# A change to a kernel

A Trainium2 kernel in Tile. Each change is traced through the code before it is run; then its result is given, and at the end why.

## The inputs

From the reference program:

~~~python
D_MODEL = 1024
BATCH = 1
SEQ = 2048
DEPTH = 1
MIX_WIDTH = D_MODEL
HEAD_DIM = 64
RWKV_WIDTH = MIX_WIDTH // 2
ATTN_WIDTH = MIX_WIDTH - RWKV_WIDTH
RWKV_HEADS = RWKV_WIDTH // HEAD_DIM
ATTN_HEADS = ATTN_WIDTH // HEAD_DIM
DECAY_LORA = 64
AAA_LORA = 64
GATE_LORA = 128
DILATED_PAIRS = ((128, 1), (512, 4), (2048, 16))
ATTN_BLOCK = 128
D_FF = -(-8 * D_MODEL // (3 * 256)) * 256
NORM_EPS = 1e-6
GN_EPS = 64e-5
RWKV_SHIFT_COLS = 3 * RWKV_WIDTH + DECAY_LORA + AAA_LORA + GATE_LORA
IN_COLS = RWKV_SHIFT_COLS + 3 * ATTN_WIDTH
kernel_name = 'hybrid_rwkv7_dilated_attn'
_first_inputs = setup_inputs
_narrow_inputs = setup_inputs
~~~

The reference program's inputs, by name, type and shape:

~~~text
x: float32 [1, 2048, 1024]
mix_norm_g: float32 [1, 1024]
w_in: float32 [1, 1024, 3328]
mu_shift: float32 [1, 1792]
decay_w0: float32 [1, 512]
decay_w2: float32 [1, 64, 512]
iclr_a0: float32 [1, 512]
iclr_a2: float32 [1, 64, 512]
gate_g2: float32 [1, 128, 512]
k_k: float32 [1, 512]
k_a: float32 [1, 512]
r_k: float32 [1, 8, 64]
ln_x_w: float32 [1, 512]
ln_x_b: float32 [1, 512]
attn_out_g: float32 [1, 512]
w_out: float32 [1, 1024, 1024]
ffn_norm_g: float32 [1, 1024]
w_gate: float32 [1, 1024, 2816]
w_up: float32 [1, 1024, 2816]
w_down: float32 [1, 2816, 1024]
final_norm_g: float32 [1024]
~~~

## The kernel

This version passes the check below. Parts that the changes do not touch are left out, as marked.

~~~python
import math
from contextlib import ExitStack
import concourse.bass as bass
import concourse.tile as tile
from concourse import mybir
from concourse.masks import make_identity
from concourse._compat import with_exitstack
F32 = mybir.dt.float32
F32R = mybir.dt.float32r
BF16 = mybir.dt.bfloat16
AF = mybir.ActivationFunctionType
ALU = mybir.AluOpType
AX = mybir.AxisListType
PSUM = bass.MemoryType.PSUM
DRAM = bass.MemoryType.DRAM
P = 128
S = 2048
D = 1024
KT = D // P
W = 512
HEADS = 8
HD = 64
TB = 512
NB = S // TB
CH = 64
NCH = TB // CH
NT = TB // P
NPAIR = W // P
D_FF = 2816
FT = D_FF // P
EPS = 1e-6
GN_EPS = 64e-5
LOGC = -0.5 * math.exp(-0.5)
SHIFT_TILES = 14
BR = ((128, 1), (512, 4), (2048, 16))
NEG = -1.0e30
def f32(ap):
    return ap.bitcast(F32)
# ... lines 39 to 64 left out
    nblocks=NB,
    dbg=None,
):
    nc = tc.nc
    dbg = dbg or {}
    ctx.enter_context(tc.manual_schedule(engines={mybir.EngineType.PE}))
    x2 = x[0]
    out2 = out[0]
    w_in2 = w_in[0]
    def dump(name, ap, idx=None):
        if name in dbg:
            dst = dbg[name] if idx is None else dbg[name][idx]
            nc.sync.dma_start(out=dst, in_=ap)
    dram = ctx.enter_context(tc.tile_pool(name="dram", bufs=1, space=DRAM))
    qT = dram.tile([W, S], F32, name="qT")
    kT = dram.tile([W, S], F32, name="kT")
    vN = dram.tile([S, HEADS, HD + 1], F32, name="vN")
    yA = dram.tile([S, W], F32, name="yA")
    cst = ctx.enter_context(tc.tile_pool(name="cst", bufs=1))
    ident = cst.tile([P, P], F32, name="ident")
    make_identity(nc, ident)
    neg_half = cst.tile([P, 16], F32, name="neg_half")
    nc.gpsimd.memset(neg_half, -0.5)
    amask = cst.tile([P, 2 * P], BF16, name="amask")
    mask4 = cst.tile([P, P // 4, 4], BF16, name="mask4")
    def build_masks():
        res = cst.tile([P, 4], F32, name="res")
        nc.vector.tensor_reduce(out=res, in_=ident.rearrange("p (a c) -> p c a", c=4), axis=AX.X, op=ALU.max)
        nc.vector.tensor_scalar(out=res, in0=res, scalar1=-1.0, scalar2=-NEG, op0=ALU.add, op1=ALU.mult)
        nc.vector.tensor_copy(out=mask4, in_=res.unsqueeze(1).to_broadcast([P, P // 4, 4]))
        nc.gpsimd.memset(amask, 0.0)
        m4 = mask4.rearrange("p a c -> p (a c)")
        for m, sign in ((amask[:, 0:P], 1), (amask[:, P:], -1), (m4, -1)):
            nc.gpsimd.affine_select(
                out=m, in_=m, pattern=[[sign, P]], base=0, channel_multiplier=-sign,
                compare_op=ALU.is_ge, fill=NEG,
            )
    rows = (
        ("mu", mu_shift[0], SHIFT_TILES),
        ("w0", decay_w0[0], NPAIR),
        ("a0", iclr_a0[0], NPAIR),
        ("kk", k_k[0], NPAIR),
        ("ka", k_a[0], NPAIR),
        ("rk", r_k[0].rearrange("h d -> (h d)"), NPAIR),
        ("mg", mix_norm_g[0], KT),
        ("fg", ffn_norm_g[0], KT),
    )
    nrow = sum(n for _, _, n in rows)
    vec = cst.tile([P, nrow], F32, name="vec")
    col = {}
    at_ = 0
    for name, _, n in rows:
        col[name] = vec[:, at_ : at_ + n]
        at_ += n
    pin = tc.keep_in_program_order
    def rms_inv(pool, ss, scale, eps, who):
        n = ss.shape[-1]
        t = pool.tile([P, n], F32, name=f"{who}_t", bufs=2)
        nc.vector.tensor_scalar(out=t, in0=ss, scalar1=scale, scalar2=eps, op0=ALU.mult, op1=ALU.add)
        r = pool.tile([P, n], F32, name=f"{who}_r", bufs=2)
        nc.gpsimd.tensor_tensor(out=r, in0=t, in1=neg_half[:, :n], op=ALU.pow)
        return r
    def drive(dense, messy, done=(), hand_over=False, rest=True):
        debt = 0.0
        for req in messy:
            if isinstance(req, tuple):
                while req not in done:
                    next(dense)
                debt = 0.0
                continue
            debt += req
            while debt > 0:
                cost = next(dense, None)
                if cost is None:
                    if hand_over:
                        return
                    debt = 0.0
                    break
                debt -= cost
        if rest:
            for _ in dense:
                pass
    class Weights:
        def __init__(self, pool, srcs, raw_bufs, bufs):
            self.pool, self.srcs, self.raw_bufs, self.bufs = pool, srcs, raw_bufs, bufs
            self.raw, self.ready, self.loaded, self.split = [], [], 0, 0
        def load(self):
            if self.loaded < len(self.srcs):
                src = self.srcs[self.loaded]
                raw = self.pool.tile([P] + list(src.shape[1:]), F32, name="wraw", tag="wraw", bufs=self.raw_bufs)
                nc.sync.dma_start(out=raw, in_=src)
                self.raw.append(raw)
                self.loaded += 1
        def halve(self):
            if self.split < len(self.srcs):
                while self.loaded <= self.split:
                    self.load()
                raw = self.raw.pop(0)
                hi = self.pool.tile(list(raw.shape), F32R, name="whi", tag="whi", bufs=self.bufs)
                nc.scalar.copy(out=hi, in_=raw)
                lo = self.pool.tile(list(raw.shape), F32R, name="wlo", tag="wlo", bufs=self.bufs)
                nc.vector.tensor_tensor(out=lo, in0=raw, in1=f32(hi), op=ALU.subtract)
                self.ready.append((hi, lo))
                self.split += 1
                while self.loaded < self.split + self.raw_bufs - 1 and self.loaded < len(self.srcs):
                    self.load()
        def take(self):
            while len(self.ready) < self.bufs - 1 and self.split < len(self.srcs):
                self.halve()
            return self.ready.pop(0)
    def three(ps, lhs, rhs, first, last):
        nc.tensor.matmul(ps, lhsT=lhs[0], rhs=rhs[0], start=first, stop=False)
        nc.tensor.matmul(ps, lhsT=lhs[0], rhs=rhs[1], start=False, stop=False)
        nc.tensor.matmul(ps, lhsT=lhs[1], rhs=rhs[0], start=False, stop=last)
    STEP = 0.65
    A_TAIL, A_START, A_FIRST, A_REST, HOLD = 0.5, 0.6, 1.1, 2.0, 1.0
    rwkv_ctx, proj_ctx = ExitStack(), ExitStack()
    chp = rwkv_ctx.enter_context(tc.tile_pool(name="chp", bufs=1, side="right"))
    ps_c = rwkv_ctx.enter_context(tc.tile_pool(name="ps_c", bufs=2, space=PSUM, side="right"))
    ps_y = rwkv_ctx.enter_context(tc.tile_pool(name="ps_y", bufs=1, space=PSUM, side="right"))
    sp = proj_ctx.enter_context(tc.tile_pool(name="sp", bufs=1))
    ps_d = proj_ctx.enter_context(tc.tile_pool(name="ps_d", bufs=2, space=PSUM))
    ps_t = proj_ctx.enter_context(tc.tile_pool(name="ps_t", bufs=2, space=PSUM))
    mgb = sp.tile([P, D], F32, name="mgb")
    nc.scalar.dma_start(out=mgb, in_=mix_norm_g[0:1].to_broadcast([P, D]))
    ones64 = chp.tile([P, CH], F32, name="ones64")
    maskS = chp.tile([P, CH], F32, name="maskS")
    maskI = chp.tile([P, CH], F32, name="maskI")
    headsel = sp.tile([P, 2], F32, name="headsel")
    reset = sp.tile([P, TB], BF16, name="reset")
    g2 = chp.tile([P, W], F32, name="g2")
    wa2 = sp.tile([P, W], F32, name="wa2")
    lnw = chp.tile([P, W], F32, name="lnw")
    lnb = chp.tile([P, W], F32, name="lnb")
    omu = sp.tile([P, SHIFT_TILES], F32, name="omu")
    w0h = sp.tile([P, NPAIR], F32, name="w0h")
    a0h = sp.tile([P, NPAIR], F32, name="a0h")
    kkh_c = sp.tile([P, NPAIR], F32, name="kkh_c")
    kah = sp.tile([P, NPAIR], F32, name="kah")
    kam = sp.tile([P, NPAIR], F32, name="kam")
    carry = sp.tile([P, SHIFT_TILES], F32, name="carry")
    def constants():
        vrow = chp.tile([nrow, P], F32, name="vrow", tag="xs", bufs=1)
        at = 0
        for _, src, n in rows:
            nc.sync.dma_start(out=vrow[at : at + n, :], in_=src.rearrange("(n p) -> n p", p=P))
            at += n
        nc.sync.dma_start(out=wa2[0:HD, :], in_=decay_w2[0])
        nc.sync.dma_start(out=wa2[HD:P, :], in_=iclr_a2[0])
        nc.sync.dma_start(out=g2, in_=gate_g2[0])
        nc.sync.dma_start(out=lnw, in_=ln_x_w[0:1].to_broadcast([P, W]))
        nc.sync.dma_start(out=lnb, in_=ln_x_b[0:1].to_broadcast([P, W]))
        nc.gpsimd.memset(carry, 0.0)
        nc.gpsimd.memset(reset, 1.0)
        nc.gpsimd.memset(reset.rearrange("p (c t) -> p c t", t=CH)[:, :, 0:1], 0.0)
        nc.gpsimd.memset(headsel, 0.0)
        nc.gpsimd.memset(headsel[0:HD, 0:1], 1.0)
        nc.gpsimd.memset(headsel[HD:P, 1:2], 1.0)
        nc.gpsimd.memset(ones64, 1.0)
        for m, base in ((maskS, -1), (maskI, 0)):
            for h in range(2):
                nc.gpsimd.affine_select(
                    out=m[h * CH : (h + 1) * CH, :], in_=ones64[h * CH : (h + 1) * CH, :],
                    pattern=[[1, CH]], base=base, channel_multiplier=-1,
                    compare_op=ALU.is_ge, fill=0.0,
                )
        vps = ps_t.tile([P, 512], F32, name="vps", tag="t")
        nc.tensor.transpose(vps[:, :nrow], vrow, ident[:nrow, :nrow])
        nc.vector.tensor_copy(out=vec, in_=vps[:, :nrow])
        for o, src, mul, add in (
            (omu, "mu", -1.0, 1.0), (w0h, "w0", 0.5, 0.0), (a0h, "a0", 0.5, 0.0), (kkh_c, "kk", 0.5, 0.0),
            (kah, "ka", 0.5, 0.0), (kam, "ka", -0.5, 1.0),
        ):
            nc.vector.tensor_scalar(out=o, in0=col[src], scalar1=mul, scalar2=add, op0=ALU.mult, op1=ALU.add)
    def new_suv():
        return chp.tile([P, NPAIR, 2, HD], F32, name="suv", bufs=4)
    ORDER = [12, 0, 4, 1, 5, 2, 6, 3, 7, 8, 9, 10, 11, 13, 22, 23, 24, 25] + list(range(14, 22))
    wq = Weights(
        sp,
        [
            w_in2[half * 512 : (half + 1) * 512, ct * P : (ct + 1) * P].rearrange("(k p) n -> p k n", p=P)
            for _ in range(NB) for ct in ORDER for half in range(2)
        ],
        2, 3,
    )
    got, done = {}, set()
    def load_x(b, i):
        rows_ = slice(b * TB + i * P, b * TB + (i + 1) * P)
        if i < 2:
            xt = sp.tile([P, 2, W], F32, name="xt", bufs=2)
            nc.sync.dma_start(out=xt, in_=x2[rows_, :].rearrange("p (h c) -> p h c", h=2))
            return [xt[:, 0], xt[:, 1]]
        halves = []
        for h, tag in enumerate((("L", "tmp"), ("Pi", "ta"))[i - 2]):
            xt = sp.tile([P, W], F32, name=f"xt_{tag}", tag=tag)
            nc.sync.dma_start(out=xt, in_=x2[rows_, h * W : (h + 1) * W])
            halves.append(xt)
        return halves
    def norm_in(halves):
        junk = sp.tile([P, 2, W], BF16, name="junk", tag="rse")
        ss = sp.tile([P, 2], F32, name="ss", bufs=2)
        for h in range(2):
            nc.scalar.activation(out=junk[:, h], in_=halves[h], func=AF.Square, accum_out=ss[:, h : h + 1])
        nc.vector.tensor_tensor(out=ss[:, 0:1], in0=ss[:, 0:1], in1=ss[:, 1:2], op=ALU.add)
        inv = rms_inv(sp, ss[:, 0:1], 1.0 / D, EPS, "mn")
        def scale():
            for h in range(2):
                pin(nc.vector.scalar_tensor_tensor(
                    out=halves[h], in0=halves[h], scalar=inv, in1=mgb[:, h * W : (h + 1) * W],
                    op0=ALU.mult, op1=ALU.mult,
                ))
        return scale
    def dense_in():
        xts = [load_x(0, i) for i in range(NT)]
        wq.load()
        for xt in xts:
            norm_in(xt)()
        later = []
        for b in range(nblocks):
            t0 = b * TB
            h_hi = sp.tile([P, KT, TB], F32R, name="h_hi")
            h_lo = sp.tile([P, KT, TB], F32R, name="h_lo")
            for i in range(NT):
                for kq in range(2):
                    pt = ps_t.tile([P, 4, P], F32, name="pt", tag="t")
                    for k in range(4):
                        nc.tensor.transpose(pt[:, k, :], xts[i][kq][:, k * P : (k + 1) * P], ident)
                    sl = (slice(None), slice(kq * 4, kq * 4 + 4), slice(i * P, (i + 1) * P))
                    nc.scalar.copy(out=h_hi[sl], in_=pt)
                    nc.vector.tensor_tensor(out=h_lo[sl], in0=pt, in1=f32(h_hi[sl]), op=ALU.subtract)
                    yield 0.8
            if b == 0:
                constants()
            yield 2.0
            for at, ct in enumerate(ORDER):
# ... lines 300 to 304 left out
                pd = ps_d.tile([P, TB], F32, name="pd", tag="d")
# ... lines 306 to 315 left out
                if ct < SHIFT_TILES:
# ... lines 317 to 320 left out
                    m = sp.tile([P, TB + 1], F32, name="mshift", bufs=1)
                    nc.vector.tensor_copy(out=m[:, 0:1], in_=carry[:, ct : ct + 1])
                    nc.scalar.activation(out=m[:, 1:], in_=pd, func=AF.Copy, scale=col["mu"][:, ct : ct + 1])
                    o = pool.tile([P, TB], F32, name=name, bufs=bufs)
                    nc.vector.scalar_tensor_tensor(
                        out=o, in0=pd, scalar=omu[:, ct : ct + 1], in1=m[:, 0:TB], op0=ALU.mult, op1=ALU.add
                    )
                    nc.vector.tensor_copy(out=carry[:, ct : ct + 1], in_=m[:, TB : TB + 1])
                    if ct == 12:
                        nc.scalar.activation(out=o[0:HD, :], in_=o[0:HD, :], func=AF.Tanh)
                    elif ct == 13:
                        nc.scalar.activation(out=o, in_=o, func=AF.Tanh, scale=0.5)
                        nc.vector.tensor_scalar(out=o, in0=o, scalar1=0.5, scalar2=0.5, op0=ALU.mult, op1=ALU.add)
                    got[b, ct] = o
                else:
                    o = sp.tile([P, TB], F32, name="qkv", bufs=1)
# ... lines 337 to 341 left out
                    else:
                        def turn_v(o=o, ct=ct, t0=t0):
                            pt = ps_t.tile([P, NT, P], F32, name="pv", tag="t")
                            for i in range(NT):
                                nc.tensor.transpose(pt[:, i, :], o[:, i * P : (i + 1) * P], ident)
                            o2 = sp.tile([P, NT, 2, HD + 1], F32, name="vn", bufs=1)
                            nc.gpsimd.memset(o2[:, :, :, HD : HD + 1], 1.0)
                            nc.scalar.copy(out=o2[:, :, :, 0:HD], in_=pt.rearrange("p i (h d) -> p i h d", d=HD))
                            h0 = (ct - 22) * 2
                            nc.scalar.dma_start(
                                out=vN[t0 : t0 + TB, h0 : h0 + 2, :].rearrange("(i p) h d -> p i (h d)", p=P),
                                in_=o2.rearrange("p i h d -> p i (h d)"),
                            )
                        later.append(turn_v)
                done.add((b, ct))
    def rwkv():
        suv_next = new_suv()
        nc.gpsimd.memset(suv_next[0:HD, :, 0, :], 0.0)
        nc.gpsimd.memset(suv_next[HD:P, :, 1, :], 0.0)
        for b in range(nblocks):
# ... lines 362 to 364 left out
            bon = chp.tile([P, NT, HEADS], F32, name="bon", bufs=1)
            pc = chp.tile([P, NCH, NPAIR], F32, name="pc", bufs=2)
            Wt, BKT, front = [], [], {}
            TAB = chp.tile([P, NPAIR * NCH, CH], F32, name="TAB")
            def start_pair(j):
                js = slice(j * P, (j + 1) * P)
                r, kx = got[b, j], got[b, 4 + j]
                zp = ps_t.tile([P, TB], F32, name="zp", tag="t")
                nc.tensor.matmul(zp, lhsT=wa2[0:HD, js], rhs=xwa[0:HD, :], start=True, stop=True)
                L = sp.tile([P, TB], F32, name="L")
                nc.scalar.activation(out=L, in_=zp, func=AF.Tanh, scale=0.5, bias=w0h[:, j : j + 1])
                ap_ = ps_t.tile([P, TB], F32, name="ap_", tag="t")
                nc.tensor.matmul(ap_, lhsT=wa2[HD:P, js], rhs=xwa[HD:P, :], start=True, stop=True)
                odd = j % 2
                ta = (chp if odd else sp).tile(
# ... lines 380 to 382 left out
                ksq = chp.tile([P, TB], F32, name="ksq", tag="sq")
                nc.scalar.activation(out=ksq, in_=kx, func=AF.Square, scale=col["kk"][:, j : j + 1])
                nc.vector.tensor_scalar(out=L, in0=L, scalar1=1.0, scalar2=None, op0=ALU.add)
                nc.vector.tensor_tensor_scan(out=L, data0=reset, data1=L, initial=0.0, op0=ALU.mult, op1=ALU.add)
                yield Y_SQ
                npz = ps_t.tile([P, NT, 2], F32, name="npz", tag="t")
# ... lines 389 to 392 left out
                n2 = sp.tile([P, NT, 2], F32, name="n2")
                nc.vector.tensor_scalar(out=n2, in0=npz, scalar1=1e-24, scalar2=None, op0=ALU.max)
                rs = sp.tile([P, NT, 2], F32, name="rs")
# ... lines 396 to 399 left out
                Pd = sp.tile([P, NCH, CH + 1], F32, name="Pd")
# ... lines 401 to 404 left out
                Pi = (chp if odd else sp).tile([P, TB], F32, name="Pi", tag="y" if odd else "Pi", bufs=1)
# ... lines 406 to 410 left out
                rse = sp.tile([P, NT * 2, HD], F32, name="rse", tag="rse")
# ... lines 412 to 414 left out
                Wj = chp.tile([P, NCH, 5, CH], F32, name=f"W{j}")
                BK = chp.tile([P, NCH, 2, CH], F32, name="BK", tag="big4", bufs=2)
                tmp = sp.tile([P, TB], F32, name="tmp")
                nc.vector.tensor_scalar(
                    out=tmp, in0=ta, scalar1=kah[:, j : j + 1], scalar2=kam[:, j : j + 1], op0=ALU.mult, op1=ALU.add
                )
                nc.vector.tensor_tensor(out=tmp, in0=kx, in1=tmp, op=ALU.mult)
# ... lines 422 to 438 left out
            for j in range(NPAIR):
# ... lines 440 to 442 left out
                rsb = ps_t.tile([P, TB], F32, name="rsb", tag="t")
# ... lines 444 to 447 left out
                kkh = sp.tile([P, TB], F32, name="kkh")
# ... lines 449 to 460 left out
                for e in range(2):
                    es = slice(e * HD, (e + 1) * HD)
                    nc.vector.scalar_tensor_tensor(
                        out=BK[es, :, e, :], in0=a3[es], scalar=1.0, in1=kk3[es], op0=ALU.add, op1=ALU.mult
                    )
                yield Y_A
# ... lines 467 to 471 left out
                bp = ps_t.tile([P, NT, 2], F32, name="bp", tag="t")
# ... lines 473 to 478 left out
                for e in range(2):
                    es = slice(e * HD, (e + 1) * HD)
                    ks = slice((1 - e) * HD, (2 - e) * HD)
                    for c0 in range(0, NCH, 4):
                        tp = ps_t.tile([P, 4, 2, CH], F32, name="tp", tag="t")
# ... lines 484 to 502 left out
                BTj = chp.tile([P, NCH, P], F32, name=f"BKT{j}")
                BKT.append(BTj)
                for c0 in range(0, NCH, 4):
                    tp = ps_t.tile([P, 4, P], F32, name="tp2", tag="t")
# ... lines 507 to 513 left out
            UT = chp.tile([P, 32, 32], F32, name="UT", tag="big4", bufs=2)
            NU = NPAIR * NCH
            nc.vector.transpose(out=UT.rearrange("p s t -> p t s"), in_=TAB[:, :, 0:32].rearrange("p u t -> p t u"))
            yield UT_WAIT
            M = chp.tile([P, 32, 32], F32, name="M", tag="big4", bufs=2)
            nc.gpsimd.memset(M, 0.0)
            nc.gpsimd.memset(M.rearrange("p a b -> p (a b)")[:, 0 : 1024 : 33], 1.0)
            for s in range(31):
                n, w = 31 - s, s + 1
                up = chp.tile([P, 256], F32, name="up", tag="xs", bufs=1)
# ... lines 524 to 528 left out
                nc.vector.tensor_tensor(
                    out=M[:, s + 1 : 32, 0:w], in0=M[:, s + 1 : 32, 0:w], in1=up3, op=ALU.add
                )
                yield INV_STEP
            M1 = chp.tile([P, NU, 32], F32, name="M1")
# ... lines 534 to 541 left out
            for g in range(0, NU, U2):
                qp = ps_c.tile([P, U2, 32], F32, name="qp", tag="c")
# ... lines 544 to 554 left out
            for g in range(0, NU, U2):
                mp = ps_c.tile([P, U2, 32], F32, name="mp", tag="c")
# ... lines 557 to 569 left out
            V = [got[b, 8 + j] for j in range(NPAIR)]
            suv, bvs, side = {}, {}, []
            def take_v(i):
                vp_ = ps_c.tile([P, NPAIR, 2, HD], F32, name="vp_", tag="c")
# ... lines 574 to 581 left out
                def bonus():
                    bv = chp.tile([P, HEADS, HD], F32, name="bv", bufs=2)
                    pin(nc.vector.tensor_tensor(
                        out=bv, in0=vp_.rearrange("p j e d -> p (j e) d"),
                        in1=bon[:, i, :].unsqueeze(2).to_broadcast([P, HEADS, HD]), op=ALU.mult,
                    ))
                    bvf = bv.rearrange("p h d -> p (h d)")
                    nc.gpsimd.tensor_tensor(out=bvf, in0=bvf, in1=lnb, op=ALU.add)
                    bvs[i] = bv
                return bonus
            def norm_out(i, ye, bv):
                y = chp.tile([P, HEADS, HD], F32, name="y", bufs=1)
                for e in range(2):
                    nc.scalar.copy(out=y[:, e : HEADS : 2, :], in_=ye[e])
                mean = chp.tile([P, HEADS], F32, name="mean")
                nc.vector.tensor_reduce(out=mean, in_=y, axis=AX.X, op=ALU.add)
                nc.vector.tensor_scalar(out=mean, in0=mean, scalar1=1.0 / HD, scalar2=None, op0=ALU.mult)
                yield
# ... lines 600 to 602 left out
                sq = chp.tile([P, HEADS, HD], F32, name="sq")
                nc.scalar.activation(out=sq, in_=y, func=AF.Square)
                yield
                var = chp.tile([P, HEADS], F32, name="var")
                nc.vector.tensor_reduce(out=var, in_=sq, axis=AX.X, op=ALU.add)
                rstd = rms_inv(chp, var, 1.0 / HD, GN_EPS, "gn")
                yield
# ... lines 610 to 615 left out
                bvf = bv.rearrange("p h d -> p (h d)")
                nc.vector.tensor_tensor(out=bvf, in0=yf, in1=bvf, op=ALU.add)
                gp = ps_c.tile([P, W], F32, name="gp", tag="c")
                nc.tensor.matmul(gp, lhsT=sg[:, i * P : (i + 1) * P], rhs=g2, start=True, stop=True)
                nc.vector.tensor_tensor(out=bvf, in0=bvf, in1=gp, op=ALU.mult)
                nc.gpsimd.dma_start(out=yA[t0 + i * P : t0 + (i + 1) * P, :], in_=bvf)
                dump("yA", bvf, slice(t0 + i * P, t0 + (i + 1) * P))
            def aside():
                if side and next(side[0], "end") == "end":
                    side.pop(0)
            take_v(0)()
            yield CH_V
            for c in range(NCH):
# ... lines 629 to 631 left out
                if q == 0:
                    ye = [ps_y.tile([P, NPAIR, HD], F32, name=f"y{e}") for e in range(2)]
                xp = ps_c.tile([P, NPAIR, HD], F32, name="xp", tag="c")
# ... lines 635 to 640 left out
                xs = chp.tile([P, NPAIR, HD], F32, name="xs", tag="xs", bufs=1)
                nc.scalar.copy(out=xs, in_=xp)
                s0p = chp.tile([P, NPAIR, HD], F32, name="s0p")
# ... lines 644 to 656 left out
                up_ = ps_c.tile([P, NPAIR, HD], F32, name="up_", tag="c")
# ... lines 658 to 668 left out
                s_ps = ps_c.tile([P, NPAIR, HD], F32, name="s_ps", tag="c")
# ... lines 670 to 675 left out
                st = chp.tile([P, NPAIR, HD], F32, name="st")
# ... lines 677 to 683 left out
                for e in range(2):
                    es = slice(e * HD, (e + 1) * HD)
                    nc.vector.tensor_tensor(out=nxt[es, :, e, :], in0=st[es], in1=s0p[es], op=ALU.add)
                for e in range(2):
                    for j in range(NPAIR):
# ... lines 689 to 694 left out
                if q == 1:
                    side.append(norm_out(i, ye, bvs.pop(i)))
                aside()
                yield CH_S
            while side:
                aside()
                yield CH_STEP
    UT_WAIT, INV_STEP, MERGE_WAIT, CH_STEP = 2.0, 0.9, 2.0, 1.3
    CH_V, CH_X, CH_U, CH_S, MERGE_STEP = 3.0, 1.3, 1.6, 1.3, 1.3
    Y_XWA, Y_KX, Y_SQ, Y_F, Y_G, Y_A, Y_C, Y_L, Y_T = 1.5, 2.0, 1.9, 3.0, 2.4, 1.5, 2.2, 6.0, 0.8
    heads_a = rwkv()
    drive(dense_in(), heads_a, done, hand_over=True)
    proj_ctx.close()
    OW = HD + 2
    OA = HD + 1
    R3 = BR[2][1]
    HH = HEADS // 2
    yB = dram.tile([S, W], F32, name="yB")
    x1p = dram.tile([S, D], F32, name="x1p")
    o2D = dram.tile([S, HEADS, OW], F32, name="o2D")
    o3A = dram.tile([TB, HEADS, OW], F32, name="o3A")
    o3B = dram.tile([S - TB, HEADS, OW], F32, name="o3B")
    ap = ctx.enter_context(tc.tile_pool(name="ap", bufs=1, reuse_waits="tile"))
    ps_s = ctx.enter_context(tc.tile_pool(name="ps_s", bufs=2, space=PSUM, reuse_waits="tile"))
    ps_p = ctx.enter_context(tc.tile_pool(name="ps_p", bufs=1, space=PSUM, reuse_waits="tile"))
    ps_o = ctx.enter_context(tc.tile_pool(name="ps_o", bufs=1, space=PSUM, reuse_waits="tile"))
    aog = ap.tile([P, W], F32, name="aog")
    nc.scalar.dma_start(out=aog, in_=attn_out_g[0:1].to_broadcast([P, W]))
    def split_q(hi, raw):
        nc.scalar.copy(out=hi, in_=raw)
        nc.vector.tensor_tensor(out=hi[HD:P], in0=raw[HD:P], in1=f32(hi[HD:P]), op=ALU.subtract)
    def split_k(hi, lo, raw):
        nc.scalar.copy(out=hi, in_=raw)
        nc.vector.tensor_tensor(out=lo, in0=raw, in1=f32(hi), op=ALU.subtract)
    def load_dup(dst, src):
        nc.sync.dma_start(out=dst[0:HD], in_=src)
        nc.sync.dma_start(out=dst[HD:P], in_=src)
    def chain_(*gens):
        for g in gens:
            yield from g
    class Unit:
        def __init__(self, group, nk, jobs, after=None):
            self.group, self.nk, self.jobs, self.after = group, nk, jobs, after
            self.n = len(group)
        def scores(self):
            n, nk = self.n, self.nk
            self.prs = [ap.tile([P, n, nk], F32, name=f"pr{nk}", tag="pr", bufs=5) for _ in self.jobs]
            ps = ps_s.tile([P, n, nk], F32, name="s_att", tag="s")
# ... lines 743 to 745 left out
            for (mask, _, o), pr in zip(self.jobs, self.prs):
                for g in range(n):
                    nc.vector.tensor_tensor_reduce(
                        out=pr[:, g, :], in0=ps[:, g, :], in1=mask, scale=1.0, scalar=NEG,
                        op0=ALU.add, op1=ALU.max, accum_out=o[:, g, HD + 1 : OW],
                    )
            for (_, _, o), pr in zip(self.jobs, self.prs):
                neg = ap.tile([P, n], F32, name=f"neg{n}", tag="neg", bufs=3)
# ... lines 754 to 760 left out
        def turned(self, j):
            n, kbs, pr = self.n, self.nk // P, self.prs[j]
            pt = ps_p.tile([P, n, kbs, P], F32, name="pt_att", tag="p")
            for g in range(n):
                for kb in range(kbs):
                    nc.tensor.transpose(pt[:, g, kb, :], pr[:, g, kb * P : (kb + 1) * P], ident)
            pts = ap.tile([P, n, kbs, P], F32, name="pts", tag="pts", bufs=2)
            cp = (nc.scalar.copy, nc.vector.tensor_copy)[turns[0] % 2]
            turns[0] += 1
            cp(out=pts, in_=pt)
            return self, j, pts
        def values(self, j, pts):
            n, kbs = self.n, self.nk // P
            _, vb, o = self.jobs[j]
            po = ps_o.tile([P, n, OA], F32, name="po", tag="o")
# ... lines 776 to 787 left out
    def flow(units, sides=(), ahead=2):
        waiting, ready = [], []
        def one():
            u = waiting.pop(0)
            for j in range(len(u.jobs)):
                now = u.turned(j)
                yield ATT
                if ready:
                    v = ready.pop(0)
                    yield from v[0].values(*v[1:])
                ready.append(now)
        for u in chain_(units, (None,)):
            if u is None:
                while waiting:
                    yield from one()
                while ready:
                    v = ready.pop(0)
                    yield from v[0].values(*v[1:])
# ... lines 806 to 816 left out
            if sides:
                cost = next(sides[0], None)
                if cost is None:
                    sides.pop(0)
                else:
                    yield cost
        for g in sides:
            yield from g
    def new_oo():
        return (
            ap.tile([P, NT, HEADS, OW], F32, name="oo1", tag="oo1", bufs=1),
            ap.tile([P, NT, HEADS, OW], F32, name="oo2", tag="oo2", bufs=1),
        )
    def attention(b):
# ... lines 831 to 836 left out
        def load_v(hp):
            h2 = slice(hp * 2, hp * 2 + 2)
            vv = ap.tile([P, 13, 2, OA], F32, name="vv", tag="v", bufs=2)
            v1 = vv[:, 0 : NT + 1]
            nc.sync.dma_start(
                out=v1[:, 1 - lead // P :], in_=vN[t0 - lead : t0 + TB, h2, :].rearrange("(n i) h d -> i n h d", i=P)
            )
            v2 = vv[:, NT + 1 :].rearrange("p (n r) h d -> p n r h d", n=2)
            for nn in range(1 - back // TB, 2):
                r0 = t0 + (nn - 1) * TB
                nc.sync.dma_start(out=v2[:, nn], in_=vN[r0 : r0 + TB, h2, :].rearrange("(i r) h d -> i r h d", r=4))
            vs[hp] = v1, v2
        def load_qk(h):
            hs = slice(h * HD, (h + 1) * HD)
            rq = ap.tile([P, TB], F32, name="rq", tag="rq", bufs=2)
            load_dup(rq, qT[hs, t0 : t0 + TB])
            rk = ap.tile([P, 2 * TB], F32, name="rk", tag="rk", bufs=1)
            load_dup(rk[:, TB - back :], kT[hs, t0 - back : t0 + TB])
            raws[h] = rq, rk
        def head(h):
            def prep():
                rq, rk = raws.pop(h)
                qq = ap.tile([P, 2, TB], F32R, name="qq", tag="qq", bufs=1)
                kh = ap.tile([P, 3 * TB + P], F32R, name="kh", tag="kh", bufs=1)
                kl = ap.tile([P, 3 * TB + P], F32R, name="kl", tag="kl", bufs=1)
# ... lines 862 to 896 left out
            def keep_half():
                half = h // HH
                h2 = slice(half * HH, (half + 1) * HH)
                nc.scalar.dma_start(
                    out=o2D[t0 : t0 + TB, h2].rearrange("(i r) h w -> i r h w", r=4), in_=oo2[:, :, h2]
                )
                if half == 0:
                    sides.append(combine(b, 0, ATT))
            half_done = h % HH == HH - 1
            if b == 0:
                o3 = ap.tile([P, NT, OW], F32, name="o3a", bufs=2)
                vb = [[v2[:, 1, r, hl, :]] for r in range(4)]
                def keep():
                    nc.scalar.dma_start(out=o3A[:, h, :].rearrange("(i r) w -> i r w", r=4), in_=o3)
                    if half_done:
                        keep_half()
# ... lines 913 to 924 left out
        def units():
            load_qk(0)
            load_v(0)
            for h in range(HEADS):
                yield from head(h)
        yield from flow(units(), sides)
    def branch3():
        cur = {}
        qs, ks = [], []
        qtodo = [(h, b) for h in range(HEADS) for b in range(NB)]
        ktodo = [(h, b) for h in range(HEADS) for b in range(NB)]
        rk = ap.tile([P, 2, TB], F32, name="rk3", tag="rk", bufs=1)
        def load_q():
            if qtodo:
                h, b = qtodo.pop(0)
                rq = ap.tile([P, TB], F32, name="rq3", tag="rq", bufs=2)
                load_dup(rq, qT[h * HD : (h + 1) * HD, b * TB : (b + 1) * TB])
                qs.append(rq)
        def load_k():
            if ktodo:
                h, b = ktodo.pop(0)
                load_dup(rk[:, b % 2], kT[h * HD : (h + 1) * HD, b * TB : (b + 1) * TB])
                ks.append(rk[:, b % 2])
        def head(h, v3, o3, hl, last):
            n = TB // R3
            def prep():
                q3 = ap.tile([P, R3, P], F32R, name="q3", tag="qq", bufs=1)
                kh3 = ap.tile([P, R3, P], F32R, name="kh3", tag="kh", bufs=1)
                kl3 = ap.tile([P, R3, P], F32R, name="kl3", tag="kl", bufs=1)
                for b in range(NB):
                    ns = slice(b * n, (b + 1) * n)
                    split_q(q3[:, :, ns], qs.pop(0).rearrange("p (i r) -> p r i", r=R3))
                    load_q()
                    split_k(kh3[:, :, ns], kl3[:, :, ns], ks.pop(0).rearrange("p (i r) -> p r i", r=R3))
                    load_k()
                    yield
                cur[h] = q3, kh3, kl3
            yield prep
            q3, kh3, kl3 = cur.pop(h)
            def keep():
                i0 = TB // R3
                nc.scalar.dma_start(
                    out=o3B[:, h - 1 : h + 1, :].rearrange("(i r) h w -> i r h w", r=R3), in_=o3[i0:]
                )
            for r0 in range(0, R3, 4):
                rr = range(r0, r0 + 4)
                yield Unit(
                    [(q3[:, r, :], kh3[:, r, :], kl3[:, r, :]) for r in rr], P,
                    [(amask[:, P:], [[v3[:, r, hl, :]] for r in rr], o3[:, r0 : r0 + 4, hl, :])],
                    keep if last and r0 + 4 == R3 else None,
                )
        def units():
            for _ in range(2):
                load_q()
                load_k()
            for hp in range(HEADS // 2):
                v3 = ap.tile([P, R3, 2, OA], F32, name="v3", tag="v", bufs=2)
                nc.sync.dma_start(
                    out=v3, in_=vN[:, hp * 2 : hp * 2 + 2, :].rearrange("(i r) h d -> i r h d", r=R3)
                )
                o3 = ap.tile([P, R3, 2, OW], F32, name="o3", tag="oo2", bufs=1)
                for hl in range(2):
                    yield from head(hp * 2 + hl, v3, o3, hl, hl == 1)
                yield None
        yield from flow(units())
    def combine(b, half, cost):
        t0 = b * TB
        oo1 = oos[b][0]
        hs = slice(half * HH, (half + 1) * HH)
        for i in range(NT):
            rows_ = slice(t0 + i * P, t0 + (i + 1) * P)
            o1 = oo1[:, i, hs]
            c2 = ap.tile([P, HH, OW], F32, name="c2", bufs=2)
            nc.gpsimd.dma_start(out=c2, in_=o2D[rows_, hs])
            c3 = ap.tile([P, HH, OW], F32, name="c3", bufs=2)
            nc.gpsimd.dma_start(
                out=c3, in_=o3A[rows_, hs] if b == 0 else o3B[t0 - TB + i * P : t0 - TB + (i + 1) * P, hs]
            )
            yield cost
            parts = (o1, c2, c3)
            mx = ap.tile([P, HH], F32, name="mx")
            nc.vector.tensor_tensor(out=mx, in0=o1[:, :, OA], in1=c2[:, :, OA], op=ALU.max)
            nc.vector.tensor_tensor(out=mx, in0=mx, in1=c3[:, :, OA], op=ALU.max)
            ew = ap.tile([P, 3, HH], F32, name="ew")
            for k in range(3):
                nc.vector.tensor_tensor(out=ew[:, k], in0=parts[k][:, :, OA], in1=mx, op=ALU.subtract)
            nc.scalar.activation(out=ew, in_=ew, func=AF.Exp, scale=0.125)
            for k in (2, 1, 0):
                (nc.gpsimd if k == 2 else nc.vector).tensor_tensor(
                    out=parts[k][:, :, 0:OA], in0=parts[k][:, :, 0:OA],
                    in1=ew[:, k].unsqueeze(2).to_broadcast([P, HH, OA]), op=ALU.mult,
                )
            yield cost
            oa = o1[:, :, 0:OA]
            nc.vector.tensor_tensor(out=oa, in0=oa, in1=c2[:, :, 0:OA], op=ALU.add)
            nc.vector.tensor_tensor(out=oa, in0=oa, in1=c3[:, :, 0:OA], op=ALU.add)
            nsq = c3[:, :, 0:HD]
            nc.scalar.activation(out=nsq, in_=o1[:, :, 0:HD], func=AF.Square)
            ssq = ap.tile([P, HH], F32, name="ssq")
            nc.vector.tensor_reduce(out=ssq, in_=nsq, axis=AX.X, op=ALU.add)
            nc.vector.tensor_scalar(out=ssq, in0=ssq, scalar1=1.0 / HD, scalar2=None, op0=ALU.mult)
            d2 = ap.tile([P, HH], F32, name="d2")
            nc.vector.tensor_tensor(out=d2, in0=o1[:, :, HD], in1=o1[:, :, HD], op=ALU.mult)
            nc.vector.scalar_tensor_tensor(out=d2, in0=d2, scalar=EPS, in1=ssq, op0=ALU.mult, op1=ALU.add)
            nc.gpsimd.tensor_tensor(out=ssq, in0=d2, in1=neg_half[:, :HH], op=ALU.pow)
            yield cost
            pin(nc.vector.tensor_tensor(
                out=o1[:, :, 0:HD], in0=o1[:, :, 0:HD], in1=ssq.unsqueeze(2).to_broadcast([P, HH, HD]), op=ALU.mult
            ))
            ybf = c2.rearrange("p h w -> p (h w)")[:, 0 : HH * HD]
            nc.gpsimd.tensor_tensor(
                out=ybf.rearrange("p (h d) -> p h d", d=HD), in0=o1[:, :, 0:HD], in1=aog.rearrange("p (h d) -> p h d", d=HD)[:, hs], op=ALU.mult
            )
            cs = slice(half * HH * HD, (half + 1) * HH * HD)
            nc.gpsimd.dma_start(out=yB[rows_, cs], in_=ybf)
            if "yB" in dbg:
                nc.sync.dma_start(out=dbg["yB"][rows_, cs], in_=ybf)
            yield cost
    oos = {}
    ATT = A_TAIL
    att0 = attention(0)
    drive(att0, heads_a, done, hand_over=True, rest=False)
    for _ in heads_a:
        pass
    rwkv_ctx.close()
    fp = ctx.enter_context(tc.tile_pool(name="fp", bufs=1, side="right", reuse_waits="tile"))
    ps_f = ctx.enter_context(tc.tile_pool(name="ps_f", bufs=4, space=PSUM, side="right", reuse_waits="tile"))
    fgb = fp.tile([P, D], F32, name="fgb")
    nc.scalar.dma_start(out=fgb, in_=ffn_norm_g[0:1].to_broadcast([P, D]))
    lgb = fp.tile([P, D], F32, name="lgb")
    nc.scalar.dma_start(out=lgb, in_=final_norm_g.unsqueeze(0).to_broadcast([P, D]))
    CHUNKS = ((0, 6), (6, 12), (12, 17), (17, 22))
    LO, HI = range(0, 4), range(4, 8)
    def piece_k(src, fs, half):
        return src[half * 512 : (half + 1) * 512, fs].rearrange("(k p) n -> p k n", p=P)
    srcs = []
    def list_out(ks):
        for dh in range(2):
            for k in ks:
                srcs.append(w_out[0][k * P : (k + 1) * P, dh * 512 : (dh + 1) * 512])
    def list_down(f0, f1, dh):
        for f in range(f0, f1):
            srcs.append(w_down[0][f * P : (f + 1) * P, dh * 512 : (dh + 1) * 512])
# ... lines 1068 to 1078 left out
                list_out(HI)
            list_down(f0, f1, 1)
    wf = Weights(fp, srcs, 2, 3)
    def new_h():
        return (
            fp.tile([P, KT, TB], F32R, name="fh_hi", bufs=1),
            fp.tile([P, KT, TB], F32R, name="fh_lo", bufs=1),
        )
    def turn_half(src, h, i, kq):
        pt = ps_s.tile([P, 4, P], F32, name="ptf", tag="s")
        for k in range(4):
            nc.tensor.transpose(pt[:, k, :], src[:, k * P : (k + 1) * P], ident)
        sl = (slice(None), slice(kq * 4, kq * 4 + 4), slice(i * P, (i + 1) * P))
        nc.scalar.copy(out=h[0][sl], in_=pt)
        nc.vector.tensor_tensor(out=h[1][sl], in0=pt, in1=f32(h[0][sl]), op=ALU.subtract)
    def take_y(b, parts, y, hold):
        todo = [(src, kq, i) for src, kq in parts for i in range(NT)]
        loaded = []
        for n in range(len(todo) + 1):
            if n < len(todo):
                src, kq, i = todo[n]
                yt = fp.tile([P, W], F32, name="yt", tag="yt", bufs=2)
                nc.sync.dma_start(out=yt, in_=src[b * TB + i * P : b * TB + (i + 1) * P])
                loaded.append((yt, i, kq))
            if n:
                yt, i, kq = loaded.pop(0)
                turn_half(yt, y, i, kq)
            yield hold if n else 5.0
    def new_x1(b, src):
        x1 = fp.tile([P, NT, D], F32, name="x1", bufs=2)
        for i in range(NT):
            nc.sync.dma_start(out=x1[:, i], in_=src[b * TB + i * P : b * TB + (i + 1) * P, :])
        return x1
    def out_proj(x1, y, ks):
        for dh in range(2):
            ds_ = slice(dh * 512, (dh + 1) * 512)
            acc = [ps_f.tile([P, 512], F32, name="acc", tag="f") for _ in range(NT)]
            for n, k in enumerate(ks):
                wh = wf.take()
                for i in range(NT):
                    ts = slice(i * P, (i + 1) * P)
                    three(acc[i], (y[0][:, k, ts], y[1][:, k, ts]), wh, n == 0, n == len(ks) - 1)
                    yield STEP
            for i in range(NT):
                nc.vector.tensor_tensor(out=x1[:, i, ds_], in0=x1[:, i, ds_], in1=acc[i], op=ALU.add)
    def normed(x1, b, h, hold):
        loaded = []
        for i in range(NT + 1):
            if i < NT:
                junk = fp.tile([P, D], BF16, name="fjunk", tag="th", bufs=1)
                ss = fp.tile([P, 1], F32, name="fss", bufs=2)
                nc.scalar.activation(out=junk, in_=x1[:, i], func=AF.Square, accum_out=ss)
                inv = rms_inv(fp, ss, 1.0 / D, EPS, "fn")
            for kq in range(2):
                if loaded:
                    turn_half(*loaded.pop(0))
                if i < NT:
                    cs = slice(kq * W, (kq + 1) * W)
                    ht = fp.tile([P, W], F32, name="ht", tag="yt", bufs=2)
                    nc.vector.scalar_tensor_tensor(
                        out=ht, in0=x1[:, i, cs], scalar=inv, in1=fgb[:, cs], op0=ALU.mult, op1=ALU.mult
                    )
                    loaded.append((ht, h, i, kq))
                yield hold
            if i < NT:
                dump("x1", x1[:, i], slice(b * TB + i * P, b * TB + (i + 1) * P))
    def gate_up(h, f, act):
        pg = ps_f.tile([P, TB], F32, name="pg", tag="f")
        pu = ps_f.tile([P, TB], F32, name="pu", tag="f")
        for ps in (pg, pu):
            for half in range(2):
                wh = wf.take()
                for k in range(4):
                    kk = half * 4 + k
                    three(ps, (wh[0][:, k, :], wh[1][:, k, :]), (h[0][:, kk, :], h[1][:, kk, :]), kk == 0, kk == KT - 1)
                    yield STEP
        th = fp.tile([P, TB], F32, name="th", tag="th", bufs=1)
        nc.scalar.activation(out=th, in_=pg, func=AF.Tanh, scale=0.5)
        nc.vector.scalar_tensor_tensor(out=th, in0=th, scalar=1.0, in1=pg, op0=ALU.add, op1=ALU.mult)
        nc.vector.scalar_tensor_tensor(out=th, in0=th, scalar=0.5, in1=pu, op0=ALU.mult, op1=ALU.mult)
        a_hi = fp.tile([P, TB], F32R, name="a_hi", bufs=6)
        nc.scalar.copy(out=a_hi, in_=th)
        a_lo = fp.tile([P, TB], F32R, name="a_lo", bufs=6)
        nc.vector.tensor_tensor(out=a_lo, in0=th, in1=f32(a_hi), op=ALU.subtract)
        act.append((a_hi, a_lo))
    def down(x1, act, dh):
        ds_ = slice(dh * 512, (dh + 1) * 512)
        acc = [ps_f.tile([P, 512], F32, name="acc", tag="f") for _ in range(NT)]
        for n, a in enumerate(act):
            wh = wf.take()
            for i in range(NT):
                ts = slice(i * P, (i + 1) * P)
                three(acc[i], (a[0][:, ts], a[1][:, ts]), wh, n == 0, n == len(act) - 1)
                yield STEP
        for i in range(NT):
            nc.vector.tensor_tensor(out=x1[:, i, ds_], in0=x1[:, i, ds_], in1=acc[i], op=ALU.add)
    def finish(x1, b):
        for i in range(NT):
            junk = fp.tile([P, D], BF16, name="fjunk", tag="th", bufs=1)
            ss = fp.tile([P, 1], F32, name="fss", bufs=2)
            nc.scalar.activation(out=junk, in_=x1[:, i], func=AF.Square, accum_out=ss)
            inv = rms_inv(fp, ss, 1.0 / D, EPS, "ln")
            nc.vector.scalar_tensor_tensor(out=x1[:, i], in0=x1[:, i], scalar=inv, in1=lgb, op0=ALU.mult, op1=ALU.mult)
            nc.sync.dma_start(out=out2[b * TB + i * P : b * TB + (i + 1) * P, :], in_=x1[:, i])
            yield 0.0
    x1s, hs_ = {}, {}
    def mix(main, side, every, lead=0):
        n = -lead
        for cost in main:
            yield cost
            n += 1
            if n > 0 and n % every == 0:
                extra = next(side, None)
                if extra is not None:
                    yield extra
        yield from side
    def put_by(b, y, ks):
        for dh in range(2):
            ds_ = slice(dh * 512, (dh + 1) * 512)
            xts = []
            for i in range(NT):
                xt = fp.tile([P, W], F32, name="xh", tag="a_hi", bufs=6)
                nc.sync.dma_start(out=xt, in_=x2[b * TB + i * P : b * TB + (i + 1) * P, ds_])
                xts.append(xt)
            acc = [ps_f.tile([P, 512], F32, name="acc", tag="f") for _ in range(NT)]
            for n, k in enumerate(ks):
                wh = wf.take()
                for i in range(NT):
                    ts = slice(i * P, (i + 1) * P)
                    three(acc[i], (y[0][:, k, ts], y[1][:, k, ts]), wh, n == 0, n == len(ks) - 1)
                    yield STEP
            for i, xt in enumerate(xts):
                nc.vector.tensor_tensor(out=xt, in0=xt, in1=acc[i], op=ALU.add)
                nc.gpsimd.dma_start(out=x1p[b * TB + i * P : b * TB + (i + 1) * P, ds_], in_=xt)
    def start(y):
        yield from take_y(0, [(yA, 0)], y, 0.6)
        x1s[0] = new_x1(0, x2)
        yield from mix(out_proj(x1s[0], y, LO), take_y(1, [(yA, 1)], y, 0.6), 3)
        x1s[1] = new_x1(1, x2)
        yield from mix(out_proj(x1s[1], y, HI), take_y(2, [(yA, 0)], y, 0.6), 3)
    def start_b(y):
        side = chain_(take_y(3, [(yA, 1)], y, 0.6), combine(0, 1, 0.2), take_y(0, [(yB, 0)], y, 0.6))
        yield from mix(chain_(put_by(2, y, LO), put_by(3, y, HI)), side, 2)
        yield from out_proj(x1s[0], y, LO)
        hs_[0] = new_h()
        yield from normed(x1s[0], 0, hs_[0], HOLD)
    def chunks(b, last):
        x1 = x1s[b]
        fin = finish(x1s[b - 1], b - 1) if b and not last else iter(())
        for c in (len(CHUNKS) - 1,) if last else range(len(CHUNKS) - 1):
            f0, f1 = CHUNKS[c]
            act = []
            for f in range(f0, f1):
                yield from mix(gate_up(hs_[b], f, act), fin, 8)
            nb = b + 1
            if last and nb < NB:
                y = new_h()
                if nb > 1:
                    x1s[nb] = new_x1(nb, x1p)
                yield from mix(down(x1, act, 0), take_y(nb, [(yB, 0)], y, 0.4), 3)
                yield from out_proj(x1s[nb], y, LO)
                hs_[nb] = new_h()
                yield from mix(down(x1, act, 1), normed(x1s[nb], nb, hs_[nb], 0.4), 1, 8)
            else:
                yield from down(x1, act, 0)
                yield from down(x1, act, 1)
    def end():
        yield from finish(x1s[NB - 1], NB - 1)
    ATT = A_START
    y01 = new_h()
    dense = chain_(start(y01), start_b(y01), chunks(0, False))
    drive(dense, att0, rest=False)
    ATT = A_FIRST
    drive(dense, chain_(branch3(), attention(1), combine(1, 1, 3 * ATT)))
    ATT = A_REST
    drive(chain_(chunks(0, True), chunks(1, False)), chain_(attention(2), combine(2, 1, 2 * ATT)))
    drive(chain_(chunks(1, True), chunks(2, False)), chain_(attention(3), combine(3, 1, 2 * ATT)))
    drive(chain_(chunks(2, True), chunks(3, False), chunks(3, True), end()), ())
_INS = ["x", "mix_norm_g", "w_in", "mu_shift", "decay_w0", "decay_w2", "iclr_a0", "iclr_a2", "gate_g2",
        "k_k", "k_a", "r_k", "ln_x_w", "ln_x_b", "attn_out_g", "w_out", "ffn_norm_g", "w_gate", "w_up",
        "w_down", "final_norm_g"]
_OUTS = [((1, 2048, 1024), "float32")]
def kernel(**inputs):
    import numpy as _np
    import concourse.bacc as _bacc
    import concourse.tile as _tile
    from concourse import mybir as _mybir
    from concourse.bass_utils import run_bass_kernel_spmd as _run
    nc = _bacc.Bacc("TRN2", target_bir_lowering=False, num_devices=1)
    arrays, args = {}, []
    for name in _INS:
        a = _np.ascontiguousarray(inputs[name])
        arrays[f"in_{name}_dram"] = a
        args.append(nc.dram_tensor(f"in_{name}_dram", a.shape, _mybir.dt.from_np(a.dtype), kind="ExternalInput").ap())
    for i, (shape, dtype) in enumerate(_OUTS):
        dt = _mybir.dt.from_np(_np.dtype(dtype))
        args.append(nc.dram_tensor(f"out_{i}_dram", shape, dt, kind="ExternalOutput").ap())
    with _tile.TileContext(nc) as tc:
        tile_hybrid_layer(tc, *args)
    r = _run(nc, [arrays], core_ids=[0])
    return r.results[0]["out_0_dram"]
~~~

## The check

Each version is built for the chip and then run in the instruction-level simulator with its race detector on. The run must end, and the outputs must be finite and agree with the reference within bounds. A version can fail by a data race, a semaphore race, a deadlock, NaN or inf, wrong values, a read of memory that it has not written, or a refusal by the build. The simulator fills memory that was never written with NaN and refuses most reads of bytes that still belong to an earlier tile. Tile gives a tile its slot at its first write; tiles of one tag take their slots in the order in which the code first writes them, while other ready work may be reordered; a deadlock over slots is found when the kernel is built.

## Change 1, to the kernel above

~~~diff
--- before.py
+++ after.py
@@ -177,7 +177,7 @@
         nc.tensor.matmul(ps, lhsT=lhs[0], rhs=rhs[1], start=False, stop=False)
         nc.tensor.matmul(ps, lhsT=lhs[1], rhs=rhs[0], start=False, stop=last)
     STEP = 0.65
-    A_TAIL, A_START, A_FIRST, A_REST, HOLD = 0.5, 0.6, 1.1, 2.0, 1.0
+    A_TAIL, A_START, A_FIRST, A_REST, HOLD = 0.5, 0.75, 1.06, 2.0, 1.0
     rwkv_ctx, proj_ctx = ExitStack(), ExitStack()
     chp = rwkv_ctx.enter_context(tc.tile_pool(name="chp", bufs=1, side="right"))
     ps_c = rwkv_ctx.enter_context(tc.tile_pool(name="ps_c", bufs=2, space=PSUM, side="right"))
@@ -1191,7 +1191,11 @@
                 extra = next(side, None)
                 if extra is not None:
                     yield extra
-        yield from side
+        for cost in side:
+            yield cost or 0.1
+    def reach(mark):
+        while mark not in done:
+            yield 0.0
     def put_by(b, y, ks):
         for dh in range(2):
             ds_ = slice(dh * 512, (dh + 1) * 512)
@@ -1217,7 +1221,7 @@
         x1s[1] = new_x1(1, x2)
         yield from mix(out_proj(x1s[1], y, HI), take_y(2, [(yA, 0)], y, 0.6), 3)
     def start_b(y):
-        side = chain_(take_y(3, [(yA, 1)], y, 0.6), combine(0, 1, 0.2), take_y(0, [(yB, 0)], y, 0.6))
+        side = chain_(take_y(3, [(yA, 1)], y, 0.6), reach("att0"), combine(0, 1, 0.2), take_y(0, [(yB, 0)], y, 0.6))
         yield from mix(chain_(put_by(2, y, LO), put_by(3, y, HI)), side, 2)
         yield from out_proj(x1s[0], y, LO)
         hs_[0] = new_h()
@@ -1248,6 +1252,7 @@
     y01 = new_h()
     dense = chain_(start(y01), start_b(y01), chunks(0, False))
     drive(dense, att0, rest=False)
+    done.add("att0")
     ATT = A_FIRST
     drive(dense, chain_(branch3(), attention(1), combine(1, 1, 3 * ATT)))
     ATT = A_REST
~~~

### Trace

1. The diff, hunk by hunk.
 - Constants: `A_START` goes from 0.6 to 0.75, `A_FIRST` from 1.1 to 1.06. These are interleaving costs; no tile or shape changes.
 - `mix`: the tail now yields `cost or 0.1`. A new generator `reach(mark)` yields 0.0 until `mark` is in `done`.
 - `start_b`: `reach("att0")` sits between `take_y(3, ...)` and `combine(0, 1, 0.2)`. This moves accesses to `oo1`, `c2`, `c3`, `yB`, `yt` and the `y` halves.
 - `done.add("att0")` after `drive(dense, att0, rest=False)`.

2. Names. `done` is created by `got, done = {}, set()` in the same function and is never rebound in the printed lines. `dense_in` adds tuples; the string cannot equal one. `drive` tests `req in done` only for tuple requests. `reach` is defined before `start_b` first runs. No name is missing.

3. Can `reach` spin for ever while the build is being traced? While `dense` lasts, `while debt > 0: cost = next(dense, None)` ends only if positive costs come. While the main part of the `mix` lives, each 0.0 comes after two main steps of 0.65, so debt falls. When main is exhausted, the tail turns 0.0 into 0.1: a debt of 0.75 takes about eight calls. `att0` then gets its turn. At its end `rest=False` skips the drain, and the mark is added. The loop ends.

4. Could dense be drained before the mark? The only earlier drive that touches `dense` is that one, with `rest=False`. If `att0` had already ended in `drive(att0, heads_a, ..., hand_over=True, rest=False)`, the drive over it returns at once and the mark is set. The next drive drains dense with the mark present. Closed.

5. Does the side overwrite a half of `y` too early? `put_by(2, y, LO)` has 2 x 4 x 4 = 32 yields, `put_by(3, y, HI)` another 32. The side advances every second main step. `take_y(3, [(yA, 1)])` has 5 steps, done by main step 10, before the HI reads begin after step 32. `combine(0, 1)` has 4 x 4 = 16 steps. `take_y(0, [(yB, 0)])` writes LO from its second step, side step 23, main step 46 at the earliest; LO was last read at 32. `reach` can only delay this. Afterwards `out_proj(x1s[0], y, LO)` starts only when the whole side has ended, so it reads the yB data.

6. Does `combine(0, 1)` read complete data? It reads `oos[b][0]`, `o2D[rows_, hs]` and `o3A`. The writers are the units of `att0` and `keep_half` / `keep` inside it. With a larger `A_START`, dense runs further per attention step: without a gate, `combine(0, 1)` might come before head 7. The gate puts it after the whole of `att0`, including its appended `combine(0, 0, ...)`, which `for g in sides: yield from g` drains. Both halves of `yB` for block 0 are then traced before `take_y(0, [(yB, 0)])`. Attention's body is partly left out; this order does not depend on it.

7. Is it now too late for `oo1`? `oo1` has `bufs=1`, and `attention(1)` takes a new one after `branch3()`. `branch3` has 8 heads x 4 units = 32 units, each with at least `yield ATT` in `one()`: at least 32 x 1.06, about 34, of dense work. If main has ended, combine costs about 16 x 0.2 = 3.2. If main still lives, a side step costs at most 1.3 + 0.2 = 1.5, so 24 for combine, plus at most 7.4 and some main steps for a remaining `take_y(3)`. That worst case is about 38, slightly above the floor of 34.

8. The floor of step 7 is refined. `values` also yields (partly left out). Also, `take_y(3)` is unlikely to remain: the passing code issued combine after `att0` with 0.6 per request, and 0.75 only moves dense forward by a quarter at the end of `att0`. The old gap was larger in dense work. Closed with small doubt.

9. `oo2`: the `o3` of `branch3` reuses its slot; `combine(0, 1)` reads `oo1`, `o2D` and `o3A`, never `oo2`. `c2`, `c3`, `mx`, `ew`: two combines never overlap in trace order, since `combine(0, 0)` is over before the mark and `combine(1, 0)` comes from the middle of `attention(1)`.

10. PE is in manual order. The yB transposes wait for DMA loads of `yB`, whose producers depend on attention transposes and matmuls traced earlier on PE. No backward wait arises. PSUM tag `"s"` is filled and emptied inside `turn_half` without a yield.

11. Other uses of `mix`: `finish` yields 0.0, now 0.1 in a tail; only pacing. Order inside each generator, and so the `wf.take()` sequence, stays.

12. Forecast: the riskiest access is the read of `oo1` in `combine(0, 1)`. `while mark not in done` closes its early side, and the length of `branch3` its late side. The version should pass.

Verdict before the run: it passes the check (chance of passing: 87 in 100).

### Result

The version passed the check.

## Why change 1 passed

A near version produced NaN or inf:

~~~text
NonfiniteError: o3A_9833 has 8448 nan elements, 25%
~~~

From that version to this one:

~~~diff
--- before.py
+++ after.py
@@ -178,7 +178,5 @@
         nc.tensor.matmul(ps, lhsT=lhs[1], rhs=rhs[0], start=False, stop=last)
     STEP = 0.65
-    A_TAIL, A_START, A_FIRST, A_REST, HOLD = 0.5, 0.6, 1.1, 2.0, 1.0
-    A_FIRST = 1.1
-    A_START = 0.75
+    A_TAIL, A_START, A_FIRST, A_REST, HOLD = 0.5, 0.75, 1.06, 2.0, 1.0
     rwkv_ctx, proj_ctx = ExitStack(), ExitStack()
     chp = rwkv_ctx.enter_context(tc.tile_pool(name="chp", bufs=1, side="right"))
@@ -1194,5 +1192,9 @@
                 if extra is not None:
                     yield extra
-        yield from side
+        for cost in side:
+            yield cost or 0.1
+    def reach(mark):
+        while mark not in done:
+            yield 0.0
     def put_by(b, y, ks):
         for dh in range(2):
@@ -1220,5 +1222,5 @@
         yield from mix(out_proj(x1s[1], y, HI), take_y(2, [(yA, 0)], y, 0.6), 3)
     def start_b(y):
-        side = chain_(take_y(3, [(yA, 1)], y, 0.6), combine(0, 1, 0.2), take_y(0, [(yB, 0)], y, 0.6))
+        side = chain_(take_y(3, [(yA, 1)], y, 0.6), reach("att0"), combine(0, 1, 0.2), take_y(0, [(yB, 0)], y, 0.6))
         yield from mix(chain_(put_by(2, y, LO), put_by(3, y, HI)), side, 2)
         yield from out_proj(x1s[0], y, LO)
@@ -1251,4 +1253,5 @@
     dense = chain_(start(y01), start_b(y01), chunks(0, False))
     drive(dense, att0, rest=False)
+    done.add("att0")
     ATT = A_FIRST
     drive(dense, chain_(branch3(), attention(1), combine(1, 1, 3 * ATT)))
~~~

The easiest place to break is `combine(0, 1, 0.2)`, which loads heads 4 to 7 of `o3A` by `c3`. Those heads are written by `keep` inside `att0`, another generator, so only the interleaving decides whether the write comes first in the code. With the load first, it has no earlier write to wait for and reads the simulator's NaN fill (a rule of the check).

The near version already had `A_START` at 0.75 but no gate. Its message fits: one load covers `[P, HH, OW]`, that is 128 x 4 x 66 = 33792 elements, and 8448 = 128 x 66 is one head, 25%. So dense work reached `combine(0, 1)` with one head of the half not yet kept; likely head 7, which the message does not name.

Now `reach("att0")` stands before `combine`, and `done.add("att0")` runs only after the drive over `att0` ends, so every `keep` precedes the load. `yield cost or 0.1` stops the gate from becoming an endless loop in `while debt > 0` once the main part of `mix` is exhausted. `A_FIRST` changed too, but acts only after `att0`. In the starting kernel nothing but the slower `A_START` of 0.6 kept the order.

On a chip. No chip run of this version is shown, and a pass in the simulator leaves that open.

The trace in hindsight. The forecast was right. Step 6 decided it, naming the ungated danger before head 7, and step 3 closed the endless loop that the gate could have caused. No step's arithmetic is false: 32 main steps per `put_by`, 16 in `combine`, 33.92 as the floor from `branch3` and about 38 as the worst case all recount. Step 8's "Closed with small doubt" rested on partly left-out `values` and on a guess about the old gap. Step 12's "the length of `branch3` its late side" therefore claims more than the steps show, since 33.92 is below 38. Step 9's claim that combines never overlap leans on the same point. The pass shows only that this late side brought no deadlock over the slot of `oo1` for this schedule, which the build would have found.

To carry over. When pacing constants between two interleaved generators change, check that each DRAM read in one is placed after its writes in the other by an explicit gate, and that a waiting generator yields a positive cost wherever a cost loop could spin on it.
